# A change to a kernel

A Trainium2 kernel in raw Bass. Each change is traced through the code before it is run; then its result is given, and at the end why.

## The inputs

From the reference program:

~~~python
D_MODEL = 1024
BATCH = 1
SEQ = 256
DEPTH = 1
D_MIX = D_MODEL
HEAD_DIM = 64
D_RWKV = D_MIX // 2
D_NSA = D_MIX - D_RWKV
RWKV_HEADS = D_RWKV // HEAD_DIM
NSA_Q_HEADS = D_NSA // HEAD_DIM
NSA_KV_HEADS = 2
NSA_GROUP = NSA_Q_HEADS // NSA_KV_HEADS
D_KV = NSA_KV_HEADS * HEAD_DIM
LORA_W = 64
LORA_A = 64
LORA_G = 128
RWKV_SIZES = (D_RWKV, D_RWKV, D_RWKV, LORA_W, LORA_A, LORA_G)
N_RWKV_COLS = sum(RWKV_SIZES)
CMP_BLOCK = 32
CMP_STRIDE = 16
CMP_HIDDEN = 256
SEL_BLOCK = 64
SEL_TOPK = 16
WINDOW = 512
Q_BLOCK = 128
NSA_SIZES = (D_NSA, D_KV, D_KV, D_KV, D_KV, D_KV, D_KV, 3 * NSA_Q_HEADS)
N_NSA_COLS = sum(NSA_SIZES)
N_IN = N_RWKV_COLS + N_NSA_COLS
D_FF = -(-8 * D_MODEL // (3 * 256)) * 256
NORM_EPS = 1e-6
GN_EPS = 64e-5
NEG = -1e30
BIG = 1e30
DEPTH_2 = 2
EPS = 1e-6
BLOCK_Q = 128
D_FF_2 = 2816
GLA_HEADS = 4
GLA_DK = 64
GLA_DV = 128
GLA_GATE_RANK = 16
GLA_GATE_NORMALIZER = 16.0
GLA_CHUNK = 64
FOX_HEADS = 8
FOX_DH = 64
DSA_HEADS = 16
DSA_DH = 64
def setup_inputs(seed=0):
    out = dict(first_inputs(seed))
    for name, value in second_inputs(seed + 1).items():
        if name != "x":
            out[name + "_2"] = value
    return out
def setup_inputs(seed=0):
    import zlib
    import numpy as np
    out = dict(_drawn_inputs(seed))
    spreads = {}
    factors = {'rwkv_k_k': 2.725,
     'rwkv_lnx_w': 2.933,
     'rwkv_lnx_b': 4.095,
     'nsa_pe_k': 5.528,
     'gla_b_gate_2': 5.475,
     'gla_norm_g_2': 3.893,
     'mla_kv_norm_g_2': 8.0,
     'final_norm_g_2': 2.73}
    for name, (base, spread) in spreads.items():
        noise = np.random.default_rng([zlib.crc32(name.encode()), seed]).standard_normal(out[name].shape)
        drawn = base * np.exp(spread * noise) if base else spread * noise
        out[name] = __import__('jax').numpy.asarray(drawn.astype(out[name].dtype))
    for name, factor in factors.items():
        out[name] = (out[name] * factor).astype(out[name].dtype)
    return out
~~~

## The kernel

This version passes the check below. Parts that the changes do not touch are left out, as marked.

~~~python
from contextlib import ExitStack
import numpy as np
import concourse.bass as bass
from concourse import mybir
F32 = mybir.dt.float32
F32R = mybir.dt.float32r
U8 = mybir.dt.uint8
ALU = mybir.AluOpType
ACT = mybir.ActivationFunctionType
AX = mybir.AxisListType
P = 128
T, D = 256, 1024
TT, KC = T // P, D // P
F = 2816
FC = F // P
HD = 64
# ... lines 17 to 23 left out
SLOTS = [("w_in", 8), ("cmp_w1", 3), ("w_out", 3), ("ffn0", FC), ("ffn1", FC), ("even_in", 8), ("even_out", 3),
         ("ffn2", FC), ("ffn3", FC), ("odd_in", 5), ("uk_uv", 2), ("odd_out", 3), ("ffn4", FC)]
BASE = {}
NSLOTS = 0
for _name, _n in SLOTS:
    BASE[_name] = NSLOTS
    NSLOTS += _n
# ... lines 31 to 49 left out
ODD_ITEMS = ([("ki", 0)] + [("ckv", t) for t in range(TT)] + [("small", t) for t in range(TT)]
             + [("qi", j) for j in range(4)] + [("q", j) for j in range(8)])
UKV_ITEMS = [("kh", j) for j in range(8)] + [("vh", t, n) for t in range(TT) for n in range(2)]
# ... lines 53 to 59 stand in the diff
        def sb(name, shape, dt=F32):
            at[name] = nc.sbuf_base
            return ctx.enter_context(nc.sbuf_tensor(name, shape, dt))
        def over(name, shape, under, skip=0):
            return nc.alloc_sbuf_tensor_at(name, shape, F32R, offset=at[under] + 4 * skip)
        names = ("x0_loaded x1_loaded first_loaded consts_loaded masks_loaded masks_ready gain0 gain1 land0 land1 land2 land3 free0 free1 free2 free3 "
                 "a_step v_step g_step ss_ready rstd_ready xn_ready x_done xT_ps uT_a uT_v "
                 "acc0_done gu_ps silu_ready h_mul h_hi h_ready gu_done down_done hi_a hi_b lo_a lo_b hi_blk lo_blk small_hi small_lo uT_hi uT_lo rwkv_ready y_hi y_lo wo_hi wo_lo op_chunk op_acc item_ps item_ev "
# ... lines 68 to 73 left out
                 "c_ss c_rs c_n c_ps c_ev idx_ps idx_relu idx_acc sel_ready t5_ps t5_sb t5_out t5_in "
                 "stored").split()
        s = {n: ctx.enter_context(nc.semaphore(n)) for n in names}
        x = sb("x", [P, TT, D])
        xn = sb("xn", [P, TT, D])
        uT = sb("uT", [P, KC, T])
        yT = sb("yT", [P, KC, T])
        gb = sb("gb", [P, 2, D])
# ... lines 82 to 86 left out
        WK = 20480
        wk = sb("wk", [P, WK])
        ps = [ctx.enter_context(nc.psum_tensor(f"ps{i}", [P, 512], F32)) for i in range(8)]
        def C(name, lo=0, hi=None):
            o, n = COL[name]
            return cst[:, o + lo:o + (n if hi is None else hi)]
        def W(off, *shape):
            n = int(np.prod(shape))
            a = wk[:, off:off + n]
# ... lines 96 to 99 left out
            return a
        ident = C("ident")
        w_gu = over("w_gu", [P, 2, 2, 2 * D], "wk")
# ... lines 103 to 109 stand in the diff
        uT_r = [over("uT_h", [P, KC, T], "uT"), over("uT_l", [P, KC, T], "yT")]
        sg = wk[:, 12 * D:12 * D + 2 * T].rearrange("p (a b) -> p a b", a=2)
        ss, rstd = small[:, 0:2], small[:, 2:4]
# ... lines 113 to 115 left out
        sgm, agm = xn[:, 0, :].rearrange("p (a b) -> p a b", b=T), xn[:, 1, :].rearrange("p (a b) -> p a b", b=T)
# ... lines 117 to 120 left out
        AA4 = [W(10240, 4, 512), W(12288, 4, 512), xn[:].rearrange("p t (u n) -> p (t u) n", n=512),
# ... lines 122 to 151 left out
        def att_units(kind):
            units = []
            for t in range(TT):
                K, tk = P * (t + 1), slice(t * P, (t + 1) * P)
                if kind == "nsa":
                    for b in range(3):
                        for h in range(8):
                            g, slope = h // 4, 2.0 ** -(h + 1)
                            u = dict(q=qT[:, h % 4, tk], scale=slope)
# ... lines 161 to 168 left out
                if kind == "fox":
                    for h in range(8):
                        units.append(dict(q=fqT[:, h // 2, tk], k=fkT[h // 4][:, h // 2 % 2, h % 2, 0:K], K=K, scale=1.0,
                                          v=[evtok[:, kt, 512 + h * HD:512 + (h + 1) * HD] for kt in range(t + 1)],
                                          head=h, tk=tk, dist=C("causal", P * (1 - t), P * (1 - t) + K)))
                if kind == "dsa":
                    for h in range(16):
                        units.append(dict(q=oqT[:, h // 2, tk], k=khT[h % 2][:, h // 2, 0:K], K=K, scale=1.0,
# ... lines 177 to 196 left out
        khT = [W(2048, 8, T), xn[:].rearrange("p t (c n) -> p (t c) n", n=T)]
# ... lines 198 to 209 left out
        USED = {"even": [[] for _ in EVEN_ITEMS], "odd": [[] for _ in ODD_ITEMS]}
        for n, it in enumerate(EVEN_ITEMS):
            if it[0] == "col":
                USED["even"][n] = [it[1]]
            if it[0] == "tok" and it[1] == 1:
                USED["even"][n] = [[16, 17], [18, 19, 20], [21, 22, 23]][it[2]]
        for n, it in enumerate(ODD_ITEMS):
            USED["odd"][n] = {"ki": [0], "ckv": [1, 2] if it[1] else [], "qi": [3 + it[1]], "q": [7 + it[1]]}.get(it[0], [])
        BLOCKS = {k: sum(len(b) for b in u) for k, u in USED.items()}
        PB = {"even": 0, "odd": BLOCKS["even"]}
# ... lines 220 to 222 left out
        for k, items in (("in", IN_ITEMS), ("even", EVEN_ITEMS), ("odd", ODD_ITEMS), ("ukv", UKV_ITEMS)):
            IB[k] = n
            n += len(items)
        PIECES = [[(0, 1, 3, 7), None, (1, 1, 6, 4)], [(0, 1, 7, 7), None, (1, 1, 8, 4)],
                  [(0, 0, 9, 7), (0, 1, 10, 7), (1, 0, 11, 7), (1, 1, 12, 4)]]
        Y0, YT0 = [0, 3, 6], [0, 2, 4]
        MIX = [(onsa, 4), (ofox, 4), (odsa, 0)]
        TN = {n: i for i, n in enumerate([0, 1, 3, 4, 5, 6, 7, 8])}
# ... lines 231 to 236 stand in the diff
            for t in range(TT):
                sp.dma_start(x[:, t, :], x_in[t * P:(t + 1) * P, :]).then_inc(s[f"x{t}_loaded"], 16)
            for i in range(RING):
# ... lines 240 to 246 stand in the diff
                    sp.wait_ge(s[f"free{j}"], r + 1)
                    sp.dma_start(ring[:, j, :],
                                 wstream[bass.ds(r * RING + (RING + j), 1)].rearrange("a p n -> p (a n)")
                                 ).then_inc(s[f"land{j}"], 16)
# ... lines 251 to 258 stand in the diff
            return ring[:, i % RING, :]
        @block.tensor
        def _(pe):
            def land(i):
                pe.wait_ge(s[f"land{i % RING}"], 16 * (i // RING + 1))
            def mm(o, l, r, start=True, stop=True):
                return pe.matmul(o, l, r, start=start, stop=stop, skip_group_check=True)
# ... lines 266 to 273 stand in the diff
                        last.then_inc(s["xT_ps"], 1)
                if n:
                    pe.wait_ge(s["uT_lo"], 4 * (SPLIT_OF[n] + 1))
# ... lines 277 to 280 left out
            def gate_up(j):
                for m in range(2):
                    for k in range(KC):
                        for n, (a, b) in enumerate(PASSES):
# ... lines 285 to 288 left out
            def down(j, start, stop):
                for t in range(TT):
                    for half in range(2):
                        for n, (a, b) in enumerate(PASSES):
                            last = mm(ps[2 * t + half][:, :], h_r[:, j % 2, a, t * P:(t + 1) * P],
                                      w_dn[:, j % 2, b, half * 512:(half + 1) * 512],
                                      start and n == 0, stop and n == 2)
                    if stop and t == 0:
                        last.then_inc(s["acc0_done"], 1)
                last.then_inc(s["down_done"], 1)
            def ffn(f):
                q = FC * f
                def step(c, r=0):
                    pe.wait_ge(s["lo_a"], r + (q + c + 1))
# ... lines 303 to 314 left out
                for c in range(2 + 4 * LOOPS, FC):
                    step(c)
                pe.wait_ge(s["lo_b"], q + FC)
                pe.wait_ge(s["h_ready"], q + FC)
                down(FC - 1, False, True)
            def piece(o, j):
                t, half, ready, bank = PIECES[o][j]
# ... lines 322 to 327 left out
                for c in range(4):
                    k = 4 * half - c0 + c
                    last = pe.transpose(ps[bank][:, c * P:(c + 1) * P], src[:, t, k * P:(k + 1) * P], ident)
                last.then_inc(s["oT_ps"], 1)
            def out_proj(o, b):
# ... lines 333 to 338 left out
                for c in range(KC):
# ... lines 340 to 344 left out
                    f = c % 3 * D
                    for t in range(TT):
                        for half in range(2):
                            for m, (a, p) in enumerate(PASSES):
                                w = (wo_h[o][:, f + half * 512:f + (half + 1) * 512],
                                     ring_r[:, (b + c // 3) % RING, f + half * 512:f + (half + 1) * 512])[p]
                                last = mm(ps[2 * t + half][:, :], uT_r[a][:, c, t * P:(t + 1) * P], w,
                                          c == 0 and m == 0, c == KC - 1 and m == 2)
                        if c == KC - 1 and t == 0:
                            last.then_inc(s["op_acc"], 1)
# ... lines 355 to 358 left out
                pe.sem_inc(s["op_acc"], 1)
# ... lines 360 to 444 left out
            def rwkv():
# ... lines 446 to 487 left out
                for t in range(TT):
# ... lines 489 to 510 left out
                    for c in range(4):
# ... lines 512 to 514 left out
                        for h in (2 * c, 2 * c + 1):
                            A, oh, hs = AA4[2 * t + h // 4], o[:, h % 2 * HD:(h % 2 + 1) * HD], slice(h * HD, (h + 1) * HD)
# ... lines 517 to 569 left out
            def attention(kind, go, value, beside={}):
                units, b = UN[kind], UB[kind]
                n = len(units)
                if kind == "dsa":
                    pe.wait_ge(s["t5_in"], 16)
# ... lines 575 to 609 left out
            def even_in():
                b = BASE["even_in"]
                for n, it in enumerate(EVEN_ITEMS):
# ... lines 613 to 620 left out
                    elif it[0] == "gz":
                        if it[1] == 0:
                            pe.wait_ge(s["item_ev"], IB["even"] + 1)
                        last = mm(bank[:, 0:T], C("gla_gate", it[1] * P, (it[1] + 1) * P)[0:16, :], gsm[0:16, :])
                    elif it[0] == "col":
                        last = col_split("even", bank, it[1])
                    else:
                        _, t, w = it
                        last = tok_split("even", bank, 17 + 3 * w, t, 0 if w else P, 3 * P)
# ... lines 630 to 632 left out
            def gla():
                pe.wait_ge(s["gla_k"], 1)
                pe.wait_ge(s["item_ev"], IB["even"] + len(EVEN_ITEMS))
# ... lines 636 to 638 left out
                for t in range(TT):
                    tk = slice(t * P, (t + 1) * P)
# ... lines 641 to 663 left out
            def odd_in():
                b = BASE["odd_in"]
                for n, it in enumerate(ODD_ITEMS):
                    q = IB["odd"] + n
                    bank = item(q)
                    if it[0] == "ki":
                        last = col_split("odd", bank, 0)
                    elif it[0] in ("qi", "q"):
                        blk = it[1] + (4 if it[0] == "q" else 0)
                        last = col_split("odd", bank, 3 + blk)
                    elif it[0] == "ckv":
                        last = tok_split("odd", bank, 2, it[1], P, 3 * P)
# ... lines 676 to 704 left out
                for n, it in enumerate(UKV_ITEMS):
# ... lines 706 to 713 left out
                    else:
                        _, t, half = it
                        if t == 0 and half == 0:
                            land(b + 1)
                        w = slot(b + 1).rearrange("p (c n) -> p c n", c=3)
                        for c in range(2):
                            last = mm(bank[:, :], cT[:, c, t * P:(t + 1) * P], w[:, c, half * 512:(half + 1) * 512],
                                      c == 0, c == 1)
                    last.then_inc(s["item_ps"], 1)
                    if it == ("kh", 7) or it == ("vh", 1, 1):
                        freed(q + 1, b if it[0] == "kh" else b + 1)
            pe.wait_ge(s["first_loaded"], 16)
# ... lines 726 to 756 stand in the diff
        def _(act):
            cnt = {}
            ready = dict.fromkeys(names, 0)
            def A(ins, name="a_step", n=1):
                cnt[name] = cnt.get(name, 0) + n
                ins.then_inc(s[name], n)
# ... lines 763 to 777 stand in the diff
                    for t in range(TT):
                        act.wait_ge(s["xT_ps"], 2 * t + 1)
                        A(act.copy(uT[:, 0:4, t * P:(t + 1) * P],
# ... lines 781 to 790 stand in the diff
                        act.copy(uT_r[0][:, c0:c0 + 4, t * P:(t + 1) * P],
                                 ps[4 + i][:, :].rearrange("p (c n) -> p c n", c=4)).then_inc(s["uT_hi"], 1)
                if n == 4:
                    act.copy(w_small[0][:, :], C("even_small")).then_inc(s["small_hi"], 1)
                if n in PROJ_OF:
                    for blk in range(1, 6):
                        hi_block(PROJ_OF[n], blk)
            def hi_block(kind, blk):
                i = BASE[kind + "_in"] + blk // 3
                act.wait_ge(s[f"land{i % RING}"], 16 * (i // RING + 1))
                f = blk % 3 * P
                act.copy(w_h[kind][blk // 3 % 2][:, :, f:f + P],
                         slot(i).rearrange("p (k f) -> p k f", k=KC)[:, :, f:f + P]).then_inc(s["hi_blk"], 1)
            def hi_after(kind, n):
                for blk in USED[kind][n]:
                    if blk + 6 < BLOCKS[kind]:
                        hi_block(kind, blk + 6)
            def hi_a(f, c, r=0, rr=0):
                q, i = FC * f, BASE[f"ffn{f}"] + c
                act.wait_ge(s[f"land{i % RING}"], rr + 16 * (i // RING + 1))
                if q + c >= 2:
                    act.wait_ge(s["gu_ps"], r + (q + c - 1))
                act.copy(w_gu[:, c % 2, 0, :], slot(i)[:, 0:2 * D]).then_inc(s["hi_a"], 1)
            def hi_b(f, c, r=0):
                q, i = FC * f, BASE[f"ffn{f}"] + c
                if q + c >= 2:
                    act.wait_ge(s["down_done"], r + (q + c - 1))
                act.copy(w_dn[:, c % 2, 0, :], slot(i)[:, 2 * D:3 * D]).then_inc(s["hi_b"], 1)
            def ffn(f):
                q = FC * f
                def step(c, r=0, rr=0):
# ... lines 822 to 825 left out
                    if c + 2 < FC:
                        hi_a(f, c + 2, r, rr)
                    if c + 1 < FC:
                        hi_b(f, c + 1, r)
                hi_b(f, 0)
                hi_a(f, 1)
# ... lines 832 to 836 left out
                for c in range(2 + 4 * LOOPS, FC):
                    step(c)
            def w_in():
                for n, it in enumerate(IN_ITEMS):
# ... lines 841 to 868 left out
                    elif name == "col" and j in (20, 21):
                        for g in range(2):
                            r = slice(g * HD, (g + 1) * HD)
# ... lines 872 to 883 left out
            def decays():
                act.wait_ge(s["csm_ready"], 1)
                for c in range(4):
                    for t in range(TT):
                        tk = slice(t * P, (t + 1) * P)
                        i = 2 * c + t
                        for o, src, sc, b0 in ((E1, cs, -DECAY, 32), (E2, cs, DECAY, 40), (E3, csp, -DECAY, 32)):
                            act.activation(o[:, c, tk], src[:, c, tk], ACT.Exp, scale=sc,
                                           bias=small[:, b0 + i:b0 + i + 1]).then_inc(s["e_ready"], 1)
                act.activation(small[:, 48:52], small[:, 52:56], ACT.Exp, scale=-DECAY).then_inc(s["e_ready"], 1)
# ... lines 894 to 938 left out
            def piece(o, j):
# ... lines 940 to 942 left out
                else:
                    t, half, _, bank = PIECES[o][j]
                    act.wait_ge(s["oT_ps"], YT0[o] + sum(p is not None for p in PIECES[o][:j + 1]))
# ... lines 946 to 948 left out
            def out_proj(o, b):
                def w_hi(c):
# ... lines 951 to 955 left out
                    act.copy(wo_h[o][:, f:f + D], slot(i)[:, f:f + D]).then_inc(s["wo_hi"], 1)
# ... lines 957 to 966 left out
            def attention(kind, beside={}):
                units, b = UN[kind], UB[kind]
                n = len(units)
                for i in range(n + 2):
                    if i in beside:
                        beside[i]()
                    if i < n:
# ... lines 974 to 979 left out
                        act.activation(Pp[:, u % 3, 0:a["K"]], SS[:, u % 3, 0:a["K"]], ACT.Exp, scale=-1.0,
                                       bias=nmax[:, u % 4:u % 4 + 1],
                                       accum_out=den[:, u % 16:u % 16 + 1]).then_inc(s["p_ready"], 1)
# ... lines 983 to 990 left out
            def even_in():
                for n, it in enumerate(EVEN_ITEMS):
# ... lines 993 to 1004 left out
                    elif it[0] == "col":
# ... lines 1006 to 1014 left out
                        else:
                            if j == 12:
                                act.wait_ge(s["pads_ready"], 5)
                            for g in range(2):
                                r = slice(g * HD, (g + 1) * HD)
# ... lines 1020 to 1024 left out
                    hi_after("even", n)
# ... lines 1026 to 1029 left out
            def log_gates():
                A(act.activation(gab, gz, ACT.Abs))
                A(act.activation(fab[0:8, :], fz[0:8, :], ACT.Abs))
                A(act.activation(gab, gab, ACT.Exp, scale=-1.0))
                A(act.activation(fab[0:8, :], fab[0:8, :], ACT.Exp, scale=-1.0))
                A(act.activation(gab, gab, ACT.Ln, bias=1.0))
                A(act.activation(fab[0:8, :], fab[0:8, :], ACT.Ln, bias=1.0), "gk_ab")
            def gla_decays():
                act.wait_ge(s["gk_cs"], 1)
                for c in range(2):
                    for t in range(TT):
                        tk = slice(t * P, (t + 1) * P)
                        i = 2 * c + t
                        act.activation(gE1[:, c, tk], gcs[:, c, tk], ACT.Exp, scale=1 / 16.0,
                                       bias=small[:, 64 + i:65 + i]).then_inc(s["e_ready"], 1)
                        act.activation(gE2[:, c, tk], gcs[:, c, tk], ACT.Exp, scale=-1 / 16.0,
                                       bias=small[:, 72 + i:73 + i]).then_inc(s["e_ready"], 1)
                act.activation(small[:, 80:82], small[:, 84:86], ACT.Exp, scale=1 / 16.0).then_inc(s["e_ready"], 1)
# ... lines 1048 to 1053 left out
            def odd_in():
                for n, it in enumerate(ODD_ITEMS):
                    q = IB["odd"] + n
# ... lines 1057 to 1060 left out
                    if it[0] == "q":
                        A(act.mul(oqT[:, j, :], bank, HD ** -0.5), "item_ev")
                        hi_after("odd", n)
# ... lines 1064 to 1071 left out
                    elif it[0] == "ki":
                        act.wait_ge(s["pads_ready"], 6)
                        for g in range(2):
                            r = slice(g * HD, (g + 1) * HD)
                            A(act.copy(kiT[r, g, :], bank[r, :]), "item_ev" if g else "a_step")
                    elif it[0] == "ckv":
                        A(act.copy(ckv[:, j, :], bank), "item_ev")
                        A(act.activation(csc, ckv[:, j, :], ACT.Square, accum_out=small[:, 88 + j:89 + j]), "c_ss")
                    else:
                        A(act.mul(wtok[:, j, :], bk[:, 0:8], 8 ** -0.5), "item_ev")
                    if it[0] != "q":
                        hi_after("odd", n)
# ... lines 1084 to 1088 left out
                for n, it in enumerate(UKV_ITEMS):
# ... lines 1090 to 1092 left out
                    if it[0] == "kh":
                        for g in range(2):
                            r = slice(g * HD, (g + 1) * HD)
# ... lines 1096 to 1098 left out
            act.dma_start(cst[:, 0:FIRST], consts_in[:, 0:FIRST]).then_inc(s["first_loaded"], 16)
            gain(0)
            act.dma_start(cst[:, FIRST:NCONST], consts_in[:, FIRST:NCONST]).then_inc(s["consts_loaded"], 16)
            act.dma_start(W(5120, MASKS), masks_in).then_inc(s["masks_loaded"], 16)
            gain(1)
# ... lines 1104 to 1136 stand in the diff
        @block.gpsimd
        def _(gp):
            cnt = {}
            def G(ins, name="g_step"):
                cnt[name] = cnt.get(name, 0) + 1
                ins.then_inc(s[name], 1)
                gp.wait_ge(s[name], cnt[name])
            def rsqrt(o, i, scale, eps, name):
                n = i.shape[1]
                G(gp.tensor_scalar(o, i, scale, eps, ALU.mult, ALU.add))
                G(gp.tensor_tensor(o, o, C("neg_half", 0, n), ALU.pow), name)
# ... lines 1148 to 1154 stand in the diff
            gp.wait_ge(s["first_loaded"], 16)
# ... lines 1156 to 1161 stand in the diff
            gp.wait_ge(s["item_ps"], IB["in"] + len(IN_ITEMS))
            G(gp.memset(AA4[3], 0.0))
            gp.wait_ge(s["ab_ready"], 1)
            for k in range(3):
                G(gp.memset(AA4[k], 0.0), "id_ready")
# ... lines 1167 to 1175 stand in the diff
            gp.wait_ge(s["item_ps"], IB["even"] + len(EVEN_ITEMS))
            G(gp.memset(gA, 0.0), "id_ready")
            G(gp.memset(gS, 0.0), "id_ready")
# ... lines 1179 to 1186 stand in the diff
            gp.wait_ge(s["xT_ps"], 4 * TN[7] + 4)
# ... lines 1188 to 1193 stand in the diff
        def _(v):
            cnt = {}
            def V(ins, name="v_step"):
                cnt[name] = cnt.get(name, 0) + 1
                ins.then_inc(s[name], 1)
                v.wait_ge(s[name], cnt[name])
            def norm(n, dst=None):
# ... lines 1201 to 1208 stand in the diff
                    for t in range(TT):
                        v.wait_ge(s["xT_ps"], 2 * t + 2)
                        V(v.tensor_copy(uT[:, 4:8, t * P:(t + 1) * P],
# ... lines 1212 to 1221 stand in the diff
                        v.tensor_tensor(uT_r[1][:, c0:c0 + 4, t * P:(t + 1) * P],
                                        ps[4 + i][:, :].rearrange("p (c n) -> p c n", c=4),
                                        uT_r[0][:, c0:c0 + 4, t * P:(t + 1) * P].bitcast(F32),
# ... lines 1225 to 1229 left out
            def lo_block(kind, blk):
                i = (BASE[kind + "_in"] + blk // 3) % RING
                v.wait_ge(s["hi_blk"], PB[kind] + blk + 1)
                f = blk % 3 * P
                view = lambda r: r[:, i, :].rearrange("p (k f) -> p k f", k=KC)[:, :, f:f + P]
                v.tensor_tensor(view(ring_r), view(ring), w_h[kind][blk // 3 % 2][:, :, f:f + P].bitcast(F32),
                                ALU.subtract).then_inc(s["lo_blk"], 1)
            def lo_a(f, c, r=0):
                q, i = FC * f, BASE[f"ffn{f}"] + c
                v.wait_ge(s["hi_a"], r + (q + c + 1))
                v.tensor_tensor(w_gu[:, c % 2, 1, :], slot(i)[:, 0:2 * D], w_gu[:, c % 2, 0, :].bitcast(F32),
                                ALU.subtract).then_inc(s["lo_a"], 1)
            def lo_b(f, c, r=0):
                q, i = FC * f, BASE[f"ffn{f}"] + c
                v.wait_ge(s["hi_b"], r + (q + c + 1))
                v.tensor_tensor(w_dn[:, c % 2, 1, :], slot(i)[:, 2 * D:3 * D], w_dn[:, c % 2, 0, :].bitcast(F32),
# ... lines 1246 to 1252 stand in the diff
                        xs = x[:, t, half * 512:(half + 1) * 512]
                        V(v.scalar_tensor_tensor(xs, ps[2 * t + half][:, :], scale, xs, ALU.mult, ALU.add),
                          "x_done" if half else "v_step")
            def ffn(f, scale):
                q = FC * f
                def step(c, r=0):
# ... lines 1259 to 1263 left out
                    if n >= 2:
                        v.wait_ge(s["down_done"], r + (n - 1))
# ... lines 1266 to 1268 left out
                    if c + 2 < FC:
                        lo_a(f, c + 2, r)
                    if c + 1 < FC:
                        lo_b(f, c + 1, r)
                lo_b(f, 0)
                lo_a(f, 1)
                step(0)
                step(1)
                with v.Fori(0, 4 * LOOPS, 4) as r:
                    for j in range(4):
# ... lines 1279 to 1285 stand in the diff
                dst = [lora[:, 0, :], lora[:, 1, :]] + [m[:, j, :] for m in (pk, pr, pv) for j in range(4)]
                def shift(js):
                    for j in js:
                        v.wait_ge(s["item_ev"], IB["in"] + order[j] + 1)
                        V(v.tensor_tensor(dst[j], raw[:, j % 4, 0:256], raw[:, j % 4, 1:257], ALU.subtract))
                        V(v.scalar_tensor_tensor(dst[j], dst[j], C("mu", j, j + 1), raw[:, j % 4, 1:257],
                                                 ALU.mult, ALU.add), "shift_ready")
# ... lines 1293 to 1306 left out
                for c in range(4):
                    V(v.tensor_scalar(tmp[:, c, :], agm[:, c, :], -1.0, C("k_a", c, c + 1), ALU.add, ALU.mult))
                V(v.scalar_tensor_tensor(kp, tmp, 1.0, pk, ALU.add, ALU.mult))
# ... lines 1310 to 1314 left out
                for c in range(4):
                    for t in range(TT):
                        tk = slice(t * P, (t + 1) * P)
                        V(v.tensor_tensor_scan(cs[:, c, tk], C("ones"), sgm[:, c, tk], 0.0, ALU.mult, ALU.add))
# ... lines 1319 to 1323 left out
                V(v.tensor_tensor(small[:, 52:56], small[:, 52:56], cs[:, :, 191], ALU.add), "csm_ready")
# ... lines 1325 to 1334 left out
            def rwkv():
# ... lines 1336 to 1354 left out
                for q in range((LEVELS - 1) * QUADS):
                    v.wait_ge(s["dM_ps"], q + 1)
                    lv, qs = q // QUADS + 1, slice(4 * (q % QUADS), 4 * (q % QUADS) + 4)
# ... lines 1358 to 1363 left out
                for hh in range(2):
                    r = slice(hh * HD, (hh + 1) * HD)
# ... lines 1366 to 1369 left out
                for t in range(TT):
# ... lines 1371 to 1374 left out
                    V(v.tensor_reduce(mean, yv, AX.X, ALU.add))
# ... lines 1376 to 1378 left out
                    V(v.tensor_reduce(small[:, 112 + 8 * t:120 + 8 * t], sq, AX.X, ALU.add), "var_ready")
# ... lines 1380 to 1382 left out
            def rwkv_out(t):
                v.wait_ge(s["ynT_ps"], t + 1)
                tk = slice(t * P, (t + 1) * P)
                for c in range(4):
                    V(v.tensor_scalar(yT[:, c, tk], ps[7][:, c * P:(c + 1) * P], C("lnx_w", c, c + 1),
                                      C("lnx_b", c, c + 1), ALU.mult, ALU.add), "ynT_ev" if c == 3 else "v_step")
                V(v.tensor_tensor(yT[:, 0:4, tk], yT[:, 0:4, tk], pv[:, :, tk], ALU.add))
# ... lines 1390 to 1395 left out
            def attention(kind, beside, before_last):
                units, b = UN[kind], UB[kind]
                n = len(units)
                def result(grp):
# ... lines 1400 to 1403 left out
                    if kind == "nsa":
                        t, br = g // 3, g % 3
                        V(v.tensor_tensor(rden, rden, gtok[:, t, br:24:3], ALU.mult))
                        dst = onsa[:, t, :]
                    elif kind == "fox":
                        br, dst = 0, ofox[:, g, :]
                    else:
                        br, dst = 0, odsa[:, g // 2, g % 2 * 512:(g % 2 + 1) * 512]
                    dst = dst.rearrange("p (h n) -> p h n", h=8)
                    r = rden.unsqueeze(2).to_broadcast([P, 8, HD])
                    if br:
                        V(v.tensor_tensor(obr, o, r, ALU.mult))
                        V(v.tensor_tensor(dst, dst, obr, ALU.add), "o_ready")
                    else:
                        V(v.tensor_tensor(dst, o, r, ALU.mult), "o_ready")
                for i in range(n):
# ... lines 1420 to 1426 left out
                    V(v.tensor_tensor_reduce(SS[:, u % 3, 0:K], ps[u % 3][:, 0:K], a["dist"], -a["scale"], 3e38,
                                             ALU.add, ALU.min, nmax[:, u % 4:u % 4 + 1]), "max_ready")
# ... lines 1429 to 1432 left out
            def piece(o, j):
                v.wait_ge(s["y_hi"], Y0[o] + j + 1)
                if PIECES[o][j] is None:
                    ins = v.tensor_tensor(uT_r[1][:, 0:4, :], yT[:, 0:4, :], uT_r[0][:, 0:4, :].bitcast(F32),
                                          ALU.subtract)
                else:
                    t, half, _, bank = PIECES[o][j]
                    at_ = (slice(None), slice(4 * half, 4 * half + 4), slice(t * P, (t + 1) * P))
                    ins = v.tensor_tensor(uT_r[1][at_], ps[bank][:, :].rearrange("p (c n) -> p c n", c=4),
                                          uT_r[0][at_].bitcast(F32), ALU.subtract)
                ins.then_inc(s["y_lo"], 1)
            def w_lo(o, b, c):
                v.wait_ge(s["wo_hi"], KC * o + c + 1)
                i, f = (b + c // 3) % RING, c % 3 * D
                v.tensor_tensor(ring_r[:, i, f:f + D], ring[:, i, f:f + D], wo_h[o][:, f:f + D].bitcast(F32),
# ... lines 1448 to 1453 left out
            def out_proj(o, b):
                if o == 2:
                    piece(o, 2)
                w_lo(o, b, 2)
# ... lines 1458 to 1464 stand in the diff
                v.wait_ge(s["item_ev"], IB["even"] + EVEN_ITEMS.index(("gz", 1)) + 1)
                V(v.tensor_scalar(gmn, gz, 0.0, None, ALU.min))
                V(v.tensor_scalar(fmn[0:8, :], fz[0:8, :], 0.0, None, ALU.min))
# ... lines 1468 to 1470 left out
                for t in range(TT):
                    V(v.tensor_tensor_scan(fsum[0:8, t * P:(t + 1) * P], C("ones")[0:8, :],
                                           fmn[0:8, t * P:(t + 1) * P],
                                           fsum[0:8, t * P - 1:t * P] if t else 0.0, ALU.mult, ALU.add),
                      "v_step")
                V(v.tensor_scalar(fneg[0:8, :], fsum[0:8, :], -1.0, None, ALU.mult))
                for c in range(2):
                    for t in range(TT):
                        tk = slice(t * P, (t + 1) * P)
                        V(v.tensor_tensor_scan(gcs[:, c, tk], C("ones"), gmn[:, c, tk], 0.0, ALU.mult, ALU.add))
# ... lines 1481 to 1484 left out
                V(v.tensor_tensor(small[:, 84:86], small[:, 84:86], gcs[:, :, 191], ALU.add), "gk_cs")
                for blk in range(10, 18):
                    lo_block("even", blk)
# ... lines 1488 to 1490 left out
                for blk in range(18, BLOCKS["even"]):
                    lo_block("even", blk)
            def gla():
                v.wait_ge(s["id_ready"], 5)
                for t in range(TT):
# ... lines 1496 to 1502 left out
                    if not t:
                        v.wait_ge(s["s_ps"], 2)
                        for hh in range(2):
                            r = slice(hh * HD, (hh + 1) * HD)
# ... lines 1507 to 1511 left out
                for t in range(TT):
# ... lines 1513 to 1516 left out
                    V(v.tensor_reduce(small[:, 136 + 4 * t:140 + 4 * t], sq, AX.X, ALU.add), "var_ready")
# ... lines 1518 to 1520 left out
                for t in range(TT):
                    v.wait_ge(s["ynT_ps"], 3 + t)
                    tk = slice(t * P, (t + 1) * P)
                    V(v.scalar_tensor_tensor(yT[:, 0:4, tk], ps[t][:, :].rearrange("p (c n) -> p c n", c=4),
                                             C("gla_norm"), goT[:, :, tk], ALU.mult, ALU.mult), "gla_ready")
            def odd_in():
                for blk in range(1, 7):
                    lo_block("odd", blk)
# ... lines 1529 to 1532 left out
                for t in range(TT):
                    K = P * (t + 1)
                    for h in range(8):
                        n = 8 * t + h
                        if n == 0:
                            for blk in range(7, 14):
                                lo_block("odd", blk)
                        if n == 2:
                            lo_block("odd", 14)
                        v.wait_ge(s["idx_relu"], n + 1)
                        rl, sc = idxs[:, n % 2, 0:K], score[:, 0:K]
                        if h:
                            V(v.scalar_tensor_tensor(sc, rl, wtok[:, t, h:h + 1], sc, ALU.mult, ALU.add), "idx_acc")
# ... lines 1546 to 1548 left out
                    V(v.tensor_tensor(sc, sc, causal, ALU.add))
                    for r in range(TOPK // 8):
                        V(v.max(small[:, 152:160], sc))
                        V(v.match_replace(sc, small[:, 152:160], sc, -3e38))
                    V(v.tensor_scalar(sc, sc, -2e38, NEG, ALU.is_gt, ALU.mult))
# ... lines 1554 to 1582 stand in the diff
def column_blocks(w, cols, width=3 * P):
    cols = np.concatenate([cols, np.full((-len(cols)) % width, -1)])
    w = np.concatenate([w, np.zeros((w.shape[0], 1), w.dtype)], axis=1)[:, cols]
    return [np.ascontiguousarray(w[:, i:i + width].reshape(KC, P, width).transpose(1, 0, 2)).reshape(P, SLOT)
            for i in range(0, len(cols), width)]
def row_blocks(w):
    w = np.concatenate([w, np.zeros((P, D), w.dtype)]).reshape(3, 3, P, D)
    return [np.ascontiguousarray(w[i].transpose(1, 0, 2)).reshape(P, SLOT) for i in range(3)]
def ffn_slots(gate, up, down):
    g, u = (m.reshape(KC, P, FC, P).transpose(2, 1, 0, 3).reshape(FC, P, D) for m in (gate, up))
    return list(np.concatenate([g, u, down.reshape(FC, P, D)], axis=2))
# ... lines 1594 to 1599 left out
def lay_out(i):
# ... lines 1601 to 1624 left out
    uk = i["mla_w_uk_2"][0].transpose(2, 0, 1).reshape(2, P, D).transpose(1, 0, 2).reshape(P, 2 * D)
    uv = i["mla_w_uv_2"][0].transpose(1, 0, 2).reshape(2, P, D).transpose(1, 0, 2).reshape(P, 2 * D)
# ... lines 1627 to 1629 left out
    wstream = np.stack(slots)
    assert wstream.shape == (NSLOTS, P, SLOT)
    gains = [i["norm1_g"][0], i["norm2_g"][0], i["norm_f_g"]] + [i["norm_g_2"][a, b] for a in range(2) for b in range(3)]
    gains = np.concatenate(gains + [i["final_norm_g_2"]])
    gains = np.ascontiguousarray(np.broadcast_to(gains, (P, gains.size)))
# ... lines 1635 to 1648 left out
    c = {
# ... lines 1650 to 1652 left out
        "even_small": small_w(np.concatenate([ev, np.zeros((D, 1), ev.dtype)], axis=1),
# ... lines 1654 to 1673 left out
    return {"x_in": np.ascontiguousarray(i["x"][0]), "wstream": wstream, "gains": gains, "consts_in": consts,
            "masks_in": masks}
def kernel(**inputs):
# ... lines 1677 to 1681 left out
    scratch = nc.dram_tensor("t5_row", (16, 384), F32, kind="Internal").ap()
    out = nc.dram_tensor("out_dram", (T, D), F32, kind="ExternalOutput").ap()
# ... lines 1684 to 1686 left out
~~~

## The check

Each version is built for the chip and then run in the instruction-level simulator with its race detector on. The run must end, and the outputs must be finite and agree with the reference within bounds. A version can fail by a data race, a semaphore race, a deadlock, NaN or inf, wrong values, a read of memory that it has not written, or a refusal by the build. The simulator fills memory that was never written with NaN and refuses most reads of bytes that still belong to an earlier tile.

## Change 1, to the kernel above

~~~diff
--- before.py
+++ after.py
@@ -53,7 +53,7 @@
 FIRST = COL["reverse"][0]
 RWKV_UNITS = 16
 QUADS = RWKV_UNITS // 4
-def build(nc, x_in, wstream, gains, consts_in, masks_in, scratch, out):
+def build(nc, x_in, wstream, gains, consts_in, masks_in, scratch, out, upto=99):
     ctx = ExitStack()
     with ctx:
         at = {}
@@ -103,7 +103,7 @@
         w_dn = over("w_dn", [P, 2, 2, D], "wk", 8 * D)
         h_r = over("h_r", [P, 2, 2, T], "ffb")
         ring_r = over("ring_r", [P, RING, SLOT], "ring")
-        w_h = {"even": [over(f"even_h{i}", [P, KC, 3 * P], "wk", o) for i, o in enumerate((9728, 17408))],
+        w_h = {"even": [over(f"even_h{i}", [P, KC, 3 * P], "wk", o) for i, o in enumerate((17408, 9728))],
                "odd": [over(f"odd_h{i}", [P, KC, 3 * P], "wk", o) for i, o in enumerate((4096, 9216))]}
         w_small = [over(f"even_small{i}", [P, KC * 40], "wk", 14336 + KC * 40 * i) for i in range(2)]
         wo_h = [over(f"out_h{i}", [P, SLOT], "wk", o) for i, o in enumerate((13312, 12800, 12288))]
@@ -231,6 +231,7 @@
         SPLIT_OF = {n: i for i, n in enumerate([1, 3, 4, 5, 6, 7, 8])}
         PROJ_OF = {4: "even", 7: "odd"}
         FFN_OF = {1: 0, 3: 1, 5: 2, 6: 3, 8: 4}
+        AHEAD = {1: 1, 2: 3, 4: 4, 5: 5, 6: 6, 8: 8}
         LOOPS = (FC - 6) // 4
         @block.sync
         def _(sp):
@@ -240,7 +241,7 @@
                 if i == 1:
                     sp.wait_ge(s["consts_loaded"], 16)
                 sp.dma_start(ring[:, i, :], wstream[i]).then_inc(s[f"land{i}"], 16)
-            NS = NSLOTS
+            NS = {0: 8, 1: 8, 2: 11, 3: 14, 4: 36, 5: 58, 6: 66, 7: 69, 8: 113, 9: 120, 10: 123}.get(upto, NSLOTS)
             rounds = (NS - RING) // RING
             with sp.Fori(0, rounds) as r:
                 for j in range(RING):
@@ -251,8 +252,18 @@
             for i in range(RING * (rounds + 1), NS):
                 sp.wait_ge(s[f"free{i % RING}"], i // RING)
                 sp.dma_start(ring[:, i % RING, :], wstream[i]).then_inc(s[f"land{i % RING}"], 16)
+            if upto < 12:
+                L = {0: 0, 1: 0, 2: 0, 3: 0, 4: 2, 5: 3, 6: 4, 7: 4, 8: 6, 9: 7, 10: 7, 11: 9}[upto]
+                g = 2 if L == 0 else min(L, 8) + 2
+                sp.wait_ge(s["masks_loaded"], 16)
+                xd = {3: 1, 4: 3, 5: 4, 6: 4, 7: 5, 8: 7, 9: 7, 10: 7, 11: 8}.get(upto, 0)
+                if xd: sp.wait_ge(s["x_done"], 2 * xd)
+                sp.wait_ge(s["gain0"], 16 * ((g + 1) // 2))
+                sp.wait_ge(s["gain1"], 16 * (g // 2))
+                if upto >= 6: sp.wait_ge(s["t5_out"], 16)
+                if upto >= 9: sp.wait_ge(s["t5_in"], 16)
             for t in range(TT):
-                sp.wait_ge(s["xn_ready"], 2 * 9 + t + 1)
+                sp.wait_ge(s["xn_ready"], 4 * 9 + 2 * t + 2 if upto >= 12 else 1)
                 sp.dma_start(out[t * P:(t + 1) * P, :], x[:, t, :]).then_inc(s["stored"], 16)
             sp.wait_ge(s["stored"], 16 * TT)
         def slot(i):
@@ -266,8 +277,8 @@
             def norm_T(n):
                 k = TN[n]
                 for t in range(TT):
-                    pe.wait_ge(s["xn_ready"], 2 * n + t + 1)
                     for half in range(2):
+                        pe.wait_ge(s["xn_ready"], 4 * n + 2 * t + half + 1)
                         for c in range(4):
                             last = pe.transpose(ps[4 + 2 * t + half][:, c * P:(c + 1) * P],
                                                 xn[:, t, (4 * half + c) * P:(4 * half + c + 1) * P], ident)
@@ -726,31 +737,42 @@
             norm_T(0)
             pe.wait_ge(s["consts_loaded"], 16)
             w_in()
+            if upto < 1: return
             compress()
             rwkv_tok()
             rwkv()
+            if upto < 2: return
             attention("nsa", "cmp_ready", 2, {6: lambda: rwkv_T(0), 18: lambda: rwkv_T(1), 32: lambda: piece(0, 0)})
+            if upto < 3: return
             out_proj(0, BASE["w_out"])
+            if upto < 4: return
             norm_T(1)
             ffn(0)
+            if upto < 5: return
             norm_T(3)
             ffn(1)
+            if upto < 6: return
             norm_T(4)
             mm(ps[7][0:16, 0:384], C("t5")[0:32, :], C("t5_onehot")[0:32, :]).then_inc(s["t5_ps"], 1)
             pe.wait_ge(s["t5_sb"], 1)
             even_in()
             gla()
             tok_T(ogla, 2)
+            if upto < 7: return
             attention("fox", "gla_ready", 2, {14: lambda: piece(1, 0)})
             out_proj(1, BASE["even_out"])
+            if upto < 8: return
             norm_T(5)
             ffn(2)
             norm_T(6)
             ffn(3)
+            if upto < 9: return
             norm_T(7)
             odd_in()
+            if upto < 10: return
             attention("dsa", "item_ev", IB["ukv"] + len(UKV_ITEMS), {16: lambda: piece(2, 0), 24: lambda: piece(2, 1)})
             out_proj(2, BASE["odd_out"])
+            if upto < 11: return
             norm_T(8)
             ffn(4)
         @block.scalar
@@ -763,15 +785,21 @@
                 act.wait_ge(s[name], cnt[name])
             def gain(n):
                 if n >= 2:
-                    act.wait_ge(s["xn_ready"], 2 * (n - 1))
+                    act.wait_ge(s["xn_ready"], 4 * (n - 1))
                 act.dma_start(gb[:, n % 2, :], gains[:, n * D:(n + 1) * D]).then_inc(s[f"gain{n % 2}"], 16)
             def norm(n):
+                if n in AHEAD:
+                    if AHEAD[n] == 4:
+                        hi_block("even", 0)
+                    else:
+                        hi_a(FFN_OF[AHEAD[n]], 0)
                 for t in range(TT):
                     if n:
                         act.wait_ge(s["x_done"], 2 * (n - 1) + t + 1)
                     else:
                         act.wait_ge(s[f"x{t}_loaded"], 16)
-                    A(act.activation(xn[:, t, :], x[:, t, :], ACT.Square, accum_out=ss[:, t:t + 1]), "ss_ready")
+                    A(act.activation(xn[:, t, :], x[:, t, :], ACT.Square, scale=D ** -0.5, accum_out=ss[:, t:t + 1]),
+                      "ss_ready")
                 if 1 <= n <= 8:
                     gain(n + 1)
                 if n == 0:
@@ -781,10 +809,8 @@
                                    ps[4 + 2 * t][:, :].rearrange("p (c n) -> p c n", c=4)), "uT_a")
                 if n in SPLIT_OF:
                     k = TN[n]
-                    if n in FFN_OF:
-                        hi_a(FFN_OF[n], 0)
-                    else:
-                        hi_block(PROJ_OF[n], 0)
+                    if n == 7:
+                        hi_block("odd", 0)
                     for i in range(4):
                         act.wait_ge(s["xT_ps"], 4 * k + i + 1)
                         c0, t = 4 * (i % 2), i // 2
@@ -1104,33 +1130,44 @@
             act.wait_ge(s["first_loaded"], 16)
             norm(0)
             w_in()
+            if upto < 1: return
             compress()
             rwkv()
+            if upto < 2: return
             attention("nsa", {34: lambda: piece(0, 0)})
+            if upto < 3: return
             out_proj(0, BASE["w_out"])
+            if upto < 4: return
             norm(1)
             ffn(0)
             norm(2)
+            if upto < 5: return
             norm(3)
             ffn(1)
+            if upto < 6: return
             norm(4)
             act.wait_ge(s["t5_ps"], 1)
             A(act.copy(ffb[0:16, 0:2, :].rearrange("p a b -> p (a b)")[:, 0:384], ps[7][0:16, 0:384]), "t5_sb")
             act.dma_start(scratch, ffb[0:16, 0:2, :].rearrange("p a b -> p (a b)")[:, 0:384]).then_inc(s["t5_out"], 16)
             even_in()
             gla()
+            if upto < 7: return
             attention("fox", {15: lambda: piece(1, 0)})
             out_proj(1, BASE["even_out"])
             act.wait_ge(s["t5_out"], 16)
+            if upto < 8: return
             norm(5)
             ffn(2)
             norm(6)
             ffn(3)
+            if upto < 9: return
             norm(7)
             act.dma_start(bias16, bass.AP(scratch.tensor, 0, [[1, P], [384, 16], [1, T]])).then_inc(s["t5_in"], 16)
             odd_in()
+            if upto < 10: return
             attention("dsa", {18: lambda: piece(2, 0), 26: lambda: piece(2, 1)})
             out_proj(2, BASE["odd_out"])
+            if upto < 11: return
             norm(8)
             ffn(4)
             norm(9)
@@ -1148,7 +1185,7 @@
             def norm(n):
                 for t in range(TT):
                     gp.wait_ge(s["ss_ready"], 2 * n + t + 1)
-                    rsqrt(rstd[:, t:t + 1], ss[:, t:t + 1], 1.0 / D, 1e-6, "rstd_ready")
+                    G(gp.tensor_scalar(rstd[:, t:t + 1], ss[:, t:t + 1], 1e-6, -0.5, ALU.add, ALU.pow), "rstd_ready")
             G(gp.memset(raw[:, :, 0:1], 0.0), "scan_in")
             G(gp.memset(zk[:, 2, :], 0.0), "scan_in")
             G(gp.memset(zv[:, 2, :], 0.0), "scan_in")
@@ -1156,6 +1193,7 @@
             norm(0)
             gp.wait_ge(s["masks_loaded"], 16)
             G(gp.tensor_copy(msk[:], W(5120, MASKS)), "masks_ready")
+            if upto < 1: return
             for k in (ksT, kwT, kcT[:]):
                 G(gp.memset(k, 0.0), "pads_ready")
             G(gp.memset(Sst, 0.0))
@@ -1167,9 +1205,12 @@
             for t in range(TT):
                 gp.wait_ge(s["var_ready"], t + 1)
                 rsqrt(small[:, 96 + 8 * t:104 + 8 * t], small[:, 112 + 8 * t:120 + 8 * t], 1.0 / HD, 64e-5, "grs_ready")
+            if upto < 4: return
             norm(1)
             norm(2)
+            if upto < 5: return
             norm(3)
+            if upto < 6: return
             norm(4)
             for k in fkT:
                 G(gp.memset(k, 0.0), "pads_ready")
@@ -1179,8 +1220,10 @@
             for t in range(TT):
                 gp.wait_ge(s["var_ready"], 2 + t + 1)
                 rsqrt(small[:, 128 + 4 * t:132 + 4 * t], small[:, 136 + 4 * t:140 + 4 * t], 1.0 / P, 1e-6, "grs_ready")
+            if upto < 8: return
             norm(5)
             norm(6)
+            if upto < 9: return
             norm(7)
             G(gp.memset(kiT, 0.0), "pads_ready")
             G(gp.memset(khT[0], 0.0), "pads_ready")
@@ -1188,6 +1231,8 @@
             G(gp.memset(khT[1], 0.0), "pads_ready")
             gp.wait_ge(s["c_ss"], 2)
             rsqrt(small[:, 90:92], small[:, 88:90], 1.0 / 256, 1e-6, "c_rs")
+            if upto < 10: return
+            if upto < 11: return
             norm(8)
             norm(9)
         @block.vector
@@ -1201,8 +1246,10 @@
                 v.wait_ge(s[f"gain{n % 2}"], 16 * (n // 2 + 1))
                 for t in range(TT):
                     v.wait_ge(s["rstd_ready"], 2 * n + t + 1)
-                    V(v.scalar_tensor_tensor((xn if dst is None else dst)[:, t, :], x[:, t, :], rstd[:, t:t + 1],
-                                             gb[:, n % 2, :], ALU.mult, ALU.mult), "xn_ready")
+                    for half in range(2):
+                        hs = slice(half * 512, (half + 1) * 512)
+                        V(v.scalar_tensor_tensor((xn if dst is None else dst)[:, t, hs], x[:, t, hs], rstd[:, t:t + 1],
+                                                 gb[:, n % 2, hs], ALU.mult, ALU.mult), "xn_ready")
                     if n == 2:
                         v.sem_inc(s["x_done"], 1)
                 if n == 0:
@@ -1212,10 +1259,8 @@
                                         ps[5 + 2 * t][:, :].rearrange("p (c n) -> p c n", c=4)), "uT_v")
                 if n in SPLIT_OF:
                     f = SPLIT_OF[n]
-                    if n in FFN_OF:
-                        lo_a(FFN_OF[n], 0)
-                    else:
-                        lo_block(PROJ_OF[n], 0)
+                    if n == 7:
+                        lo_block("odd", 0)
                     for i in range(4):
                         v.wait_ge(s["uT_hi"], 4 * f + i + 1)
                         c0, t = 4 * (i % 2), i // 2
@@ -1246,7 +1291,12 @@
                                 ALU.subtract).then_inc(s["lo_b"], 1)
                 v.wait_ge(s["lo_b"], r + (q + c + 1))
                 v.sem_inc(s[f"free{i % RING}"], 1)
-            def residual(scale, first, n, last, m):
+            def residual(scale, first, n, last, m, norm_next):
+                if norm_next in AHEAD:
+                    if AHEAD[norm_next] == 4:
+                        lo_block("even", 0)
+                    else:
+                        lo_a(FFN_OF[AHEAD[norm_next]], 0)
                 for t, (sem, k) in enumerate(((first, n), (last, m))):
                     v.wait_ge(s[sem], k)
                     for half in range(2):
@@ -1279,7 +1329,7 @@
                         step(2 + j, r)
                 for c in range(2 + 4 * LOOPS, FC):
                     step(c)
-                residual(scale, "acc0_done", f + 1, "down_done", q + FC)
+                residual(scale, "acc0_done", f + 1, "down_done", q + FC, (2, 4, 6, 7, 9)[f])
             def w_in():
                 v.wait_ge(s["scan_in"], 3)
                 order = {j: n for n, it in enumerate(IN_ITEMS) if it[0] == "col" for j in [it[1]]}
@@ -1458,7 +1508,7 @@
                 piece(o, len(PIECES[o]) - 1)
                 for c in range(3, KC):
                     w_lo(o, b, c)
-                residual(1.0, "op_acc", 2 * o + 1, "op_acc", 2 * o + 2)
+                residual(1.0, "op_acc", 2 * o + 1, "op_acc", 2 * o + 2, (1, 5, 8)[o])
             def even_in():
                 for blk in range(1, 10):
                     lo_block("even", blk)
@@ -1554,29 +1604,40 @@
                     V(v.tensor_tensor(selm[:, t, 0:K], sc, causal, ALU.add), "sel_ready")
             norm(0)
             w_in()
+            if upto < 1: return
             rwkv()
+            if upto < 2: return
             compress()
             attention("nsa", {8: lambda: rwkv_out(0), 20: lambda: rwkv_out(1), 35: lambda: piece(0, 0)},
                       lambda: first_parts(0, BASE["w_out"]))
+            if upto < 3: return
             out_proj(0, BASE["w_out"])
+            if upto < 4: return
             norm(1)
             ffn(0, 1.0)
             norm(2, x)
+            if upto < 5: return
             norm(3)
             ffn(1, 0.5)
+            if upto < 6: return
             norm(4)
             even_in()
             gla()
+            if upto < 7: return
             attention("fox", {15: lambda: piece(1, 0)}, lambda: first_parts(1, BASE["even_out"]))
             out_proj(1, BASE["even_out"])
+            if upto < 8: return
             norm(5)
             ffn(2, 0.5)
             norm(6)
             ffn(3, 0.5)
+            if upto < 9: return
             norm(7)
             odd_in()
+            if upto < 10: return
             attention("dsa", {19: lambda: piece(2, 0), 27: lambda: piece(2, 1)}, lambda: first_parts(2, BASE["odd_out"]))
             out_proj(2, BASE["odd_out"])
+            if upto < 11: return
             norm(8)
             ffn(4, 0.5)
             norm(9, x)
~~~

### Trace

1. Hunks in diff order.
   - `build` gains `upto=99`.
   - `w_h["even"]` offsets are swapped: index 0 at word 17408 of `wk`, index 1 at 9728.
   - The `AHEAD` table is new.
   - `NS` is looked up by `upto`. A block of waits is guarded by `upto < 12`. The store wait on `xn_ready` becomes `4 * 9 + 2 * t + 2`.
   - PE `norm_T` waits on `xn_ready` per half. Banks ps4 to ps7 are unchanged.
   - Early `return`s appear on PE, ACT, Pool and DVE.
   - `gain` waits `4 * (n - 1)`.
   - ACT `norm` runs `hi_a(.., 0)` or `hi_block("even", 0)` before the `x_done` wait. Only n == 7 keeps the late form. Square takes `scale=D ** -0.5`.
   - Pool `norm` becomes one `tensor_scalar` add/pow.
   - DVE `norm` writes in halves and increments `xn_ready` four times a norm.
   - `residual` gains `norm_next` and runs the lo split first. The callers pass (2, 4, 6, 7, 9)[f] and (1, 5, 8)[o].

2. The `upto` parts. With 99, no return is taken, `.get(99, NSLOTS)` gives NSLOTS, and the `upto < 12` block emits nothing. Slot sum: 8+3+3+22+22+8+3+22+22+5+2+3+22 = 145, unchanged. The kernel is complete, so this is not a stub.

3. Do the `xn_ready` counts agree? Norm n raises it from 4n to 4n+4.
   - PE n=0: t=0 waits 1, 2; t=1 waits 3, 4. n=4: 17 to 20. n=8: 33 to 36.
   - The gain for n+1, issued in norm n, waits 4n, so norms 0 to n-1 have read `gb[:, (n-1)%2]`, the half being replaced.
   - Stores: t=0 waits 38, t=1 waits 40, after both halves of each t of norm 9 with `dst=x`.
   - Apart from `V`'s wait on its own increment, no other printed line waits on this semaphore. Counts close.

4. Is x complete where the in-place norm(2, x) signals? Each half reads and writes the same `hs`, and `V` waits on its own increment. `v.sem_inc(s["x_done"], 1)` stays outside the half loop, so each t adds one. ACT norm(3) waits 2*2+t+1 = 5, 6: ffn0 brings 3, 4 (norm 1's residual brought 1, 2), and norm 2 brings 5, 6. Closed.

5. Can PE read `xn` half 0 while DVE writes half 1? The words are disjoint, 0:512 and 512:1024. PE writes ps4 and then ps5 only after the matching half. Earlier users of ps4 to ps7 are ordered no later than before, because DVE reaches its first norm instruction at the same point of its program. The next Square over `xn` waits `x_done`, which follows the PE work that consumed the transposes. Closed.

6. Arithmetic. D^-0.5 is 1/32, so Square gives x²/1024 and the accumulator gives the mean. Then (mean + 1e-6)^-0.5 equals the old value. Is add/pow legal for Pool? The operands are SBUF `[P, 1]` with two immediates. The same engine already runs `tensor_scalar` with two ops and `tensor_tensor` with `ALU.pow`. The Trainium skill does not say which ALU ops Pool takes in `tensor_scalar`. This leaves a small build risk.

7. Do the ACT and DVE ahead calls pair up?
   - ACT n=1, 2, 5, 6, 8 give FFN_OF[1, 3, 5, 6, 8] = 0, 1, 2, 3, 4; n=4 gives the even block.
   - DVE: out_proj 0, 1, 2 pass 1, 5, 8, giving ffn 0, 2, 4. ffn 0, 1, 2 pass 2, 4, 6, giving ffn 1, the even block and ffn 3. ffn 3 passes 7, and 7 is absent from `AHEAD`; both engines split odd block 0 in norm 7. ffn 4 passes 9, which does nothing.
   - Every chunk 0 is split exactly once, in the old order, so `hi_a`, `lo_a`, `hi_blk` and `lo_blk` keep their counts.

8. Can an ahead call deadlock? The `land` waits need the slot four earlier to be freed.
   - ffn0 starts at slot 14, needing slot 10 (compress).
   - ffn1: 36, needing 32 (c=18 of ffn0). even_in: 58, needing 54 (c=18 of ffn1). ffn2: 69, needing 65 (last of even_in).
   - ffn3: 91, needing 87 (c=18 of ffn2). ffn4: 123, needing 119 (second of uk_uv).
   - All of these are released before the engine reaches the ahead call, or by work that does not depend on it. `lo_a` waits for `hi_a`, and ACT's hi copy does not wait for the residual. `hi_a` also waits `gu_ps` ≥ q-1; for ffn1 that is 21, and PE reaches it without the residual. No cycle.

9. Does the early `hi_a` overwrite live `w_gu`? For ffn1, q=22: `gu_ps` ≥ 21 means gate_up of chunks 0 to 20 is complete, and chunk 20 is the last with parity 0. Chunk 21 uses `w_gu[:, 1]`. `lo_a` on DVE follows `hi_a` and inherits that order. ffn3 has q=66 and wait 65, chunk 20 of ffn2, so the same holds. `down(21)` reads `w_dn[:, 1]`, words 10240 to 12288, which are not written.

10. During out_proj, `w_gu[:, 0]` covers words 0 to 4096 of `wk`.
   - `wo_h` starts at 13312, 12800 and 12288 with 3072 words each. The moving data is in `uT_r` (under `uT` and `yT`) and the ring. None overlap.
   - The mixer outputs or `khT[0]` at 2048 might. ACT's `piece` waits `oT_ps`, and the transpose behind the last piece follows the whole attention on PE. The transposes are the last reads of the outputs. ACT's out_proj body is partly left out, but `y_hi` is awaited for that last piece on DVE, so ACT must produce it before leaving out_proj. DVE's own attention reads come before its `residual`, and before the `o_ready` that the transposes needed. Closed on the printed lines.

11. Why the swap matters: `hi_block("even", 0)` now runs while ffn1 may still use `w_dn` (8192 to 12288) and `sg` (12288 to 12800). Index 0 spans 17408 to 20480, which ends exactly at WK, and the FFN buffers stop at 12800. With the old offset this would have been a race. Index 1, 9728 to 12800, is first written by block 3, after the norm's `x_done` waits and transposes, so down and `sg` reads are over. `w_small`, 14336 to 14976, touches neither.

12. Does the swap harm the late even blocks? Blocks 18 to 20 are now at 17408 and 21 to 23 at 9728, which stays live until the last tok item. Could a buffer near 9728 be written after block 20 dies but before block 23 dies? Pool's `gA` and `gS` memsets wait for all even items on `item_ps`. DVE's gate scans run while both regions are already in use, before `lo_block` 10 to 17. ACT's `gla_decays` follows its eviction of col 11, before the tok items. The destinations of the last tok evictions stand on left-out lines, so that point cannot be settled; both regions were busy in turn for most of even_in, which makes an overlap unlikely.

13. Even block 0 on DVE: `lo_block` waits `hi_blk` ≥ PB+1, rewrites columns 0:128 of ring slot 2 (58 % 4), and PE waits for it as before. The slot had landed, by ACT's `land` wait. Closed.

14. Weighing: no certain fault appears. The riskiest new access is the hi copy of even block 0 during ffn1, closed by the swapped offset 17408 against FFN buffers ending at 12800. Remaining doubts are the Pool add/pow form and the unseen even destinations. The forecast is a pass.

Verdict before the run: it passes the check (chance of passing: 85 in 100).

### Result

The version was refused by the build.

~~~text
AssertionError: tensor_scalar on nc.gpsimd: op0=add and op1=pow must each be one of bypass, add, subtract, mult, max, min, is_equal, is_gt, is_ge, is_le, is_lt, the Pool engine's TENSOR_SCALAR op set (neuron-cc: NCC_IXCG966 "Instruction engine check failed (Pool)"; a bit-vector op pair is a Vector-engine-only form there, NCC_IBIR766). not_equal and the bit-vector ops run on nc.vector.tensor_scalar; divide, pow, mod and abs_max on neither engine's tensor_scalar
  line 1745, in kernel: build(nc, **args, scratch=scratch, out=out)
  line 1174, in build: @block.gpsimd
  line 1193, in _: norm(0)
  line 1188, in norm: G(gp.tensor_scalar(rstd[:, t:t + 1], ss[:, t:t + 1], 1e-6, -0.5, ALU.add, ALU.pow), "rstd_ready")
~~~

## Trying a fix

Step 6 raised this doubt. The message names `op0=add` and `op1=pow` in Pool's `norm(0)`: `pow` is outside its `tensor_scalar` set. The change's new line fused both ops there. Repair: `rsqrt` with scale 1.0, since Square already divides by D; its `tensor_tensor` pow stays. No other printed `tensor_scalar` uses `pow`.

~~~diff
--- before.py
+++ after.py
@@ -1186,5 +1186,5 @@
                 for t in range(TT):
                     gp.wait_ge(s["ss_ready"], 2 * n + t + 1)
-                    G(gp.tensor_scalar(rstd[:, t:t + 1], ss[:, t:t + 1], 1e-6, -0.5, ALU.add, ALU.pow), "rstd_ready")
+                    rsqrt(rstd[:, t:t + 1], ss[:, t:t + 1], 1.0, 1e-6, "rstd_ready")
             G(gp.memset(raw[:, :, 0:1], 0.0), "scan_in")
             G(gp.memset(zk[:, 2, :], 0.0), "scan_in")
~~~

`rsqrt` issues `mult`/`add`, both in the listed set, then the `tensor_tensor` pow that passed before. Only the second raises `rstd_ready`, so its counts of `2 * n + t + 1` hold, and mean plus 1e-6 to the power -0.5 is unchanged. No space is added. The build stopped before the vector block, so a later refusal, or an overlap from the swapped even offsets on left-out lines, could still show; neither looks likely. Chance of passing: 85 in 100.

The patched version passed the check.

The pass confirms that the refused op in Pool's `tensor_scalar` was the only fault the check met; the patched version was not run on a chip. The patch cures the fault: `pow` no longer stands in a `tensor_scalar`. The only order it adds is the wait inside `rsqrt` between its two instructions, which the second needs because it reads what the first wrote. It gives up the single-instruction power on Pool but keeps the scaled Square and its split norm. In the same place, a lone add with the `tensor_tensor` power is another possible form, not run here.

## Why change 1 failed

The deciding rule comes from the build message: which ops are legal depends on the instruction form and the engine, and each op of the pair is judged on its own. Before the change, `rsqrt` protected these lines by giving the power its own instruction, with the exponent as the tensor operand `C("neg_half", 0, n)`.

On a chip. The build refuses this version, so no program exists and nothing reaches a chip.

The trace in hindsight. Step 6 asked the right question and answered it from two neighbours: "The same engine already runs `tensor_scalar` with two ops and `tensor_tensor` with `ALU.pow`". It took an op that is legal in one instruction form as support for the other, called the remainder "a small build risk", and step 14 carried it into a forecast of a pass.

The printed code gave a warning. `rsqrt` spends a second instruction and a constant `neg_half` on the power, while its `tensor_scalar` holds only `mult` and `add`. None of the `tensor_scalar` calls printed from the kernel before the change uses `ALU.pow`. That does not prove the rule, but it left this op pair without a printed precedent.

Step 12 left the even destinations open because their lines are left out. The patched version keeps the swapped offsets, and its run showed no fault there.

Step 10 also mislabels an operand: in `mm(ps[2 * t + half][:, :], uT_r[a][:, c, t * P:(t + 1) * P], w, ...)` the `uT_r` slice is the stationary operand, and `w`, from `wo_h` or the ring, is the moving one. Its account of which words overlap does not depend on that.

To carry over. When a change moves an op into another instruction form, as here `ALU.pow` from a `tensor_tensor` into a `tensor_scalar`, check the op against the set allowed for that instruction on that engine; `pow` in the one form does not license it in the other. By the message, moving the same `tensor_scalar` to `nc.vector` would not make its `pow` legal either. A two-instruction sequence with a dedicated constant such as `neg_half` is a reason to ask why it was not one instruction.
